# A change to a kernel

A Trainium2 kernel in raw Bass. Each change is traced through the code before it is run; then its result is given, and at the end why.

## The inputs

From the reference program:

~~~python
D_MODEL = 1024
BATCH = 1
SEQ = 256
DEPTH = 2
CHUNK = 64
EPS = 1e-6
N_BRANCHES = 2
D_CONV = D_MODEL
CONV_KERNEL = 31
D_POOL = D_MODEL
POOL_WINDOWS = (2, 4, 8, 16)
N_POOL_GROUPS = len(POOL_WINDOWS)
POOL_GROUP = D_POOL // N_POOL_GROUPS
D_IN = 2 * D_CONV + D_POOL + N_BRANCHES * D_MODEL
N_MOD = 6
PEER_HEADS = 8
PEER_NKEYS = 128
PEER_EXPERTS = PEER_NKEYS * PEER_NKEYS
PEER_DKEY = 256
PEER_DHALF = PEER_DKEY // 2
PEER_TOPK = 16
PEER_BLOCK = 128
kernel_name = "hybrid_gated_conv_pool_peer_encoder"
_drawn_inputs = setup_inputs
def setup_inputs(seed: int = 0) -> dict:
    key = jax.random.key(seed)
    ks = jax.random.split(key, 24)
    f32 = jnp.float32
    L, D = DEPTH, D_MODEL
    nrm = lambda k, shape, s: jax.random.normal(k, shape, f32) * s
    return {
        "x": nrm(ks[0], (BATCH, SEQ, D), 1.0),
        "c": nrm(ks[1], (BATCH, D), 1.0),
        "ada_w": nrm(ks[2], (L, D, N_MOD * D), 0.5 * D ** -0.5),
        "ada_b": nrm(ks[3], (L, N_MOD * D), 0.02),
        "norm1_g": 1.0 + nrm(ks[4], (L, D), 0.05),
        "w_in": nrm(ks[5], (L, D, D_IN), D ** -0.5),
        "b_in": nrm(ks[6], (L, D_IN), 0.02),
        "conv_w": nrm(ks[7], (L, CONV_KERNEL, D_CONV), CONV_KERNEL ** -0.5),
        "conv_b": nrm(ks[8], (L, D_CONV), 0.02),
        "conv_ln_g": 1.0 + nrm(ks[9], (L, D_CONV), 0.05),
        "conv_ln_b": nrm(ks[10], (L, D_CONV), 0.02),
        "w_conv_out": nrm(ks[11], (L, D_CONV, D), D_CONV ** -0.5),
        "pool_w": nrm(ks[12], (L, N_POOL_GROUPS, POOL_GROUP, POOL_GROUP), POOL_GROUP ** -0.5),
        "pool_scale": 0.5 + nrm(ks[13], (L, D_POOL), 0.1),
        "w_out": nrm(ks[14], (L, D, D), D ** -0.5),
        "b_out": nrm(ks[15], (L, D), 0.02),
        "norm2_g": 1.0 + nrm(ks[16], (L, D), 0.05),
        "peer_wq": nrm(ks[17], (L, D, PEER_HEADS * PEER_DKEY), D ** -0.5),
        "peer_keys": nrm(ks[18], (L, PEER_HEADS, 2, PEER_NKEYS, PEER_DHALF), PEER_DHALF ** -0.5),
        "peer_u": nrm(ks[19], (L, PEER_EXPERTS, D), D ** -0.5),
        "peer_v": nrm(ks[20], (L, PEER_EXPERTS, D), 1.0),
        "final_g": 1.0 + nrm(ks[21], (D,), 0.05),
    }
def setup_inputs(seed=0):
    import zlib
    import numpy as np
    out = dict(_drawn_inputs(seed))
    spreads = {}
    factors = {'b_in': 3.423, 'conv_b': 2.781, 'conv_ln_b': 3.377}
    for name, (base, spread) in spreads.items():
        noise = np.random.default_rng([zlib.crc32(name.encode()), seed]).standard_normal(out[name].shape)
        drawn = base * np.exp(spread * noise) if base else spread * noise
        out[name] = __import__('jax').numpy.asarray(drawn.astype(out[name].dtype))
    for name, factor in factors.items():
        out[name] = (out[name] * factor).astype(out[name].dtype)
    return out
~~~

## The kernel

This version passes the check below. Parts that the changes do not touch are left out, as marked.

~~~python
import numpy as np
import concourse.bass as bass
from concourse import mybir
from concourse.alu_op_type import AluOpType as ALU
from contextlib import ExitStack
F32 = mybir.dt.float32
F32R = mybir.dt.float32r
U32 = mybir.dt.uint32
ACT = mybir.ActivationFunctionType
AX = mybir.AxisListType
P = 128
D = 1024
T = 256
DEPTH = 2
KD = D // P
KP = 3
KV = KD - KP
TT = T // P
TAPS = 31
PADC = TAPS - 1
WINDOWS = (2, 4, 8, 16)
PADP = 16
HEADS = 8
HP = 2 * HEADS
NKEYS = 128
TOPK = 16
CHUNKS = NKEYS
EPS = 1e-6
NEG = -3.0e38
SLOTS = 4
SLOT = 2048
SEC = 1024
NB = SEC // SLOTS
CPS = 2
CSEC = SLOTS * CPS
USECS = CHUNKS // CSEC
N_ADA, N_IN = 6, 5
S_ADA01 = 0
S_X = 2
S_CO = 10
S_OUT = 11
S_Y = 12
S_Q1 = 14
S_U = 15
S_V = S_U + USECS
N_SEC = S_V + USECS
W_IN, W_CO, W_OUT, W_Q, N_W = 0, 16, 24, 32, 48
X_SECTIONS = ((("in", 0), ("in", 1), ("ada", 8), ("ada", 9)),
# ... lines 49 to 55 left out
Y_SECTIONS = ((("ada", 20), ("ada", 21), ("q", 0), ("q", 1)),
              (("q", 2), ("q", 3), ("ada", 22), ("ada", 23)))
Y_PLACE = {block: (S_Y + i, s) for i, slots in enumerate(Y_SECTIONS) for s, block in enumerate(slots)}
X_PLACE = {block: (S_X + i, s) for i, slots in enumerate(X_SECTIONS) for s, block in enumerate(slots)}
def place(n):
    if n < W_CO:
        return X_PLACE["in", n // 2]
    if n < W_Q:
        return (S_CO if n < W_OUT else S_OUT), n % 8 // 2
    if n < W_Q + KD:
        return Y_PLACE["q", (n - W_Q) // 2]
    return S_Q1, n % 8 // 2
V_N1, V_BIN, V_CB, V_LG, V_LB, V_PS, V_BO, V_N2 = 0, 8, 48, 56, 64, 72, 80, 88
ROWS_A = 96
V_ADAB, V_C, V_FG = ROWS_A, ROWS_A + 48, ROWS_A + 56
ROWS_B = 64
NVEC = ROWS_A + ROWS_B
M_SH1, M_SC1, M_G1, M_SH2, M_SC2, M_G2 = (KD * i for i in range(6))
TG = 4
NTG = T // TG
TB = 8
TV = 2
def build(nc, x, c, ada_w, ada_b, norm1_g, w_in, b_in, conv_w, conv_b, conv_ln_g, conv_ln_b, w_conv_out,
          pool_w, pool_scale, w_out, b_out, norm2_g, peer_wq, peer_keys, peer_u, peer_v, final_g, out):
    ctx = ExitStack()
    with ctx:
        def sb(name, shape, dt=F32, stack=ctx):
            return stack.enter_context(nc.sbuf_tensor(name, shape, dt))
        def sem(name):
            return ctx.enter_context(nc.semaphore(name))
        ring = sb("ring", [P, SLOTS, SLOT])
        x_t = sb("x_t", [P, KD, T])
        ident = sb("ident", [P, P])
        mean_w = sb("mean_w", [P, P])
        iota = sb("iota", [P, P])
        vecs = sb("vecs", [P, DEPTH * NVEC])
        lv = sb("lv", [P, NVEC])
        st_hi = sb("st_hi", [P, 2, D], F32R)
        st_lo = sb("st_lo", [P, 2, D], F32R)
        c_act = sb("c_act", [P, KD])
        mod = sb("mod", [P, 6 * KD])
# ... lines 97 to 99 left out
        eps = sb("eps", [P, 1])
        ones = sb("ones", [P, 1])
        own = sb("own", [P, 2, TB * TG])
        ps = ctx.enter_context(nc.psum_tensor("ps", [P, 8, 512], F32))
        def tile(j):
            return ps[:, j % 4, 0:T]
        def co_tile(j):
            return ps[:, 4 + j % 2, 0:T]
        def pair(j):
            return ps[:, j // 2, (j % 2) * T:(j % 2 + 1) * T]
        def weight_tile(s, j):
            return ring[:, s, :].rearrange("p (k n) -> p k n", k=KD)[:, :, (j % 2) * P:(j % 2 + 1) * P]
        def by_group(v):
            return v.rearrange("p (k n) -> p k n", k=KD)
# ... lines 114 to 116 left out
        h = sb("h", [P, KD, T], stack=mix)
        sq = sb("sq", [P, KD, T], stack=mix)
        scaled = sb("scaled", [P, KD, T], stack=mix)
        u_pad = sb("u_pad", [P, KD, PADC + T], stack=mix)
        conv = sb("conv", [P, KD, T], stack=mix)
        p_pad = sb("p_pad", [P, KD, PADP + T], stack=mix)
        y_parts = ExitStack()
        y_hi = sb("y_hi", [P, KD, T], F32R, stack=y_parts)
        y_lo = sb("y_lo", [P, KD, T], F32R, stack=y_parts)
        y_parts.close()
        win_a = sb("win_a", [P, KD, PADP + T], stack=mix)
        win_b = sb("win_b", [P, KD, PADP + T], stack=mix)
        gate_a, gate_b, q_t = gates_q[:, 0:KD, :], gates_q[:, KD:2 * KD, :], gates_q
        pool_out = sb("pool_out", [P, KD, T], stack=mix)
        val_y = sb("val_y", [P, KD, T], stack=mix)
        keys_n = scaled[:, :, :].rearrange("p k (a n) -> p (k a) n", a=2)
        xn = val_y
        tap_p = scaled[:, 0:2 * KP, :].rearrange("p (b k) t -> p b k t", b=2)
        ada_acc = [v.rearrange("p k t -> p (k t)")[:, at:at + SEC] for v, at in (
            (pool_out, 0), (pool_out, SEC), (pool_out, 0), (pool_out, SEC), (val_y, 0), (u_pad, 0))]
        pw = sb("pw", [P, KD, 2 * P], stack=mix)
        cw_n = sb("cw_n", [124, 2, P], stack=mix)
        cw = sb("cw", [P, 2 * 124], stack=mix)
        root = sb("root", [P, T], stack=mix)
        rs = sb("rs", [P, T], stack=mix)
        rows = sb("rows", [P, 2 * DEPTH, P], stack=mix)
        mix.close()
        gs = sb("gs", [P, CHUNKS * T])
        idx_t = sb("idx_t", [P, 3, T])
        part = ExitStack()
# ... lines 147 to 154 left out
        R0 = 96 * T
        def tail(at, n, dt=F32):
            v = gs[:, R0 + at:R0 + at + n]
            return v if dt is F32 else v.bitcast(dt)
# ... lines 159 to 179 left out
        ring_full = [sem(f"ring_full{s}") for s in range(SLOTS)]
# ... lines 181 to 184 left out
        out_done = sem("out_done")
        consts_ready = sem("consts_ready")
        start_mm = sem("start_mm")
        vecs_ready = sem("vecs_ready")
        c_ready = sem("c_ready")
        x_ready = sem("x_ready")
        setup_mm = sem("setup_mm")
        setup_ready = sem("setup_ready")
        rs_ready = sem("rs_ready")
        xn_ready = sem("xn_ready")
        h_hi_ready = sem("h_hi_ready")
        ada_part = sem("ada_part")
        ada_mm = sem("ada_mm")
        w_hi = sem("w_hi")
        w_lo = sem("w_lo")
        part_mm = sem("part_mm")
        glu_ready = sem("glu_ready")
        tap_ready = sem("tap_ready")
        tap_added = sem("tap_added")
        sqc_ready = sem("sqc_ready")
        sq2_ready = sem("sq2_ready")
        sum_ready = sem("sum_ready")
        x_hi_ready = sem("x_hi_ready")
        y_out = sem("y_out")
        mod_ready = sem("mod_ready")
        sq_ready = sem("sq_ready")
        mean_mm = sem("mean_mm")
        root_ready = sem("root_ready")
        scaled_ready = sem("scaled_ready")
        h_ready = sem("h_ready")
# ... lines 215 to 254 left out
        def kview(w):
            return w.rearrange("l (k p) n -> l p k n", p=P)
# ... lines 257 to 260 left out
        pw_v = pool_w.rearrange("l g (k p) d -> l p (g k) d", p=P)
        def slot_done(eng, s, l, section, i=0):
            eng.wait_ge(slot_read[s], (l * N_SEC + i) + (section + 2))
        passed = sem("passed")
        def wait_alone(eng, semaphore, value):
            eng.wait_ge(semaphore, value)
            eng.sem_inc(passed, 1)
        block = ctx.enter_context(nc.Block())
        @block.sync
        def _(sp):
            sp.dma_start(val_y[:, :, :].rearrange("p (a k) t -> p a (k t)", a=TT),
                         x[0].rearrange("(a p) d -> p a d", p=P)).then_inc(x_in, 16)
            def load(l, first, i, s, dst, src):
                sp.wait_ge(slot_read[s], (l * N_SEC + i) + (first + 1))
                sp.dma_start(dst, src).then_inc(ring_full[s], 16)
            def stream(l, first, count, source):
                with sp.Fori(0, count) as i:
                    for s in range(SLOTS):
                        load(l, first, i, s, *source(i, s))
            def columns(l, w):
                return lambda i, s: (ring[:, s, :].rearrange("p (k n) -> p k n", k=KD),
                                     w[l, :, :, bass.ds(i * SEC + s * NB, NB)])
            def experts(l, w):
                return lambda i, s: (ring[:, s, :].rearrange("p (c d) -> p c d", c=CPS),
                                     w[l, :, bass.ds(i * CSEC + s * CPS, CPS), :])
            with sp.Fori(0, DEPTH) as l:
                def plain(first, w, section):
                    for s in range(SLOTS):
                        load(l, first, 0, s, *columns(l, w)(section, s))
# ... lines 290 to 309 left out
        def _(pool):
# ... lines 311 to 321 left out
            with pool.Fori(0, DEPTH) as l:
# ... lines 323 to 328 left out
                for tap in range(1, TAPS):
                    pool.wait_ge(tap_ready, l * TAPS + (tap + 1))
                    pool.tensor_tensor(conv[:, KV:KD, :], conv[:, KV:KD, :], tap_p[:, tap % 2, :, :],
                                       ALU.add).then_inc(tap_added, 1)
                    pool.drain()
                wait_alone(pool, z_out, l * (N_IN * KD) + (4 + 3 * KD))
                pool.drain()
                def window(dst, src, g, lo, shift):
                    k = 2 * g
                    end = PADP + T
                    pool.tensor_tensor(dst[:, k:KD, lo:end], src[:, k:KD, lo:end],
                                       src[:, k:KD, lo - shift:end - shift], ALU.add)
                    pool.drain()
# ... lines 342 to 364 left out
                def away_rows(i, n):
                    pool.wait_ge(hot2_ready, (l * NTG + i * TB) + (n + 1))
                    pool.tensor_tensor(
                        away[:, n % 2, :, :], iota[:, :].unsqueeze(1).broadcast_to([P, TG, P]),
                        idx_t[:, 2, bass.ds(i * (TB * TG) + n * TG, TG)].unsqueeze(2).broadcast_to([P, TG, P]),
                        ALU.subtract).then_inc(away_ready, 1)
                def weight_turn(i, last=False):
                    for n in range(TB):
                        if not (last and n == TB - 1):
                            away_rows(i, n + 1)
                        pool.wait_ge(hot1_eq, (l * NTG + i * TB) + (n + 1))
                        pool.tensor_tensor(
                            hot1[:, n % 2, TV:TG, :], hot1[:, n % 2, TV:TG, :],
                            idx_t[:, 1, bass.ds(i * (TB * TG) + n * TG + TV, TG - TV)].unsqueeze(2).broadcast_to(
                                [P, TG - TV, P]), ALU.mult).then_inc(hot1_weighted, 1)
# ... lines 380 to 384 left out
        def _(act):
            for l in range(DEPTH):
                at = 0
                for w, n in ((norm1_g, 8), (b_in, 40), (conv_b, 8), (conv_ln_g, 8), (conv_ln_b, 8),
                             (pool_scale, 8), (b_out, 8), (norm2_g, 8)):
                    act.dma_start(rows[at:at + n, 2 * l, :], w[l].rearrange("(r p) -> r p", p=P)).then_inc(rows_in, 16)
                    at += n
                act.dma_start(rows[0:48, 2 * l + 1, :], ada_b[l].rearrange("(r p) -> r p", p=P)).then_inc(rows_in, 16)
                act.dma_start(rows[48:56, 2 * l + 1, :], c[0].rearrange("(r p) -> r p", p=P)).then_inc(rows_in, 16)
                act.dma_start(rows[56:64, 2 * l + 1, :], final_g.rearrange("(r p) -> r p", p=P)).then_inc(rows_in, 16)
            act.sem_inc(z_out, 4)
            act.sem_inc(hot2_ready, 2)
            act.sem_inc(s_act, 2)
            act.sem_inc(ut_hi, 2)
            act.wait_ge(vecs_ready, 1)
            act.activation(c_act[:, :], vecs[:, V_C:V_C + KD], ACT.Silu).then_inc(c_ready, 1)
            def norm_root(l, n, per):
                act.activation(sq[:, :, :], x_t[:, :, :], ACT.Square).then_inc(sq_ready, 1)
                act.wait_ge(mean_mm, l * per + n)
                act.activation(root[:, :], ps[:, 6, 0:T], ACT.Sqrt, bias=eps[:, 0:1]).then_inc(root_ready, 1)
            def tap_product(l, tap):
                if tap == 0:
                    act.wait_ge(glu_ready, l * KD + KD)
                for k in range(KV, KD if tap < TAPS else KV):
                    w, u = cw[:, tap * KD + k:tap * KD + k + 1], u_pad[:, k, tap:tap + T]
                    if tap == 0:
                        last = act.activation(conv[:, k, :], u, ACT.Identity, bias=lv[:, V_CB + k:V_CB + k + 1], scale=w)
                    else:
                        if k == KV and tap > 2:
                            act.wait_ge(tap_added, l * (TAPS - 1) + (tap - 2))
                        last = act.activation(tap_p[:, tap % 2, k - KV, :], u, ACT.Copy, scale=w)
                    if k == KD - 1:
                        last.then_inc(tap_ready, 1)
            def square(l, j):
                act.wait_ge(x_sum, l * KD + (j + 1))
                act.activation(sq[:, j, :], x_t[:, j, :], ACT.Square).then_inc(sq2_ready, 1)
            def round_w(l, n):
                section, s = place(n)
                if n % 2 == 0:
                    act.wait_ge(ring_full[s], l * (N_SEC * 16) + (section + 1) * 16)
                act.wait_ge(part_mm, l * N_W + (n + 1))
                act.activation(by_group(st_hi[:, n % 2, :]), weight_tile(s, n), ACT.Copy).then_inc(w_hi, 1)
            with act.Fori(0, DEPTH) as l:
                act.wait_ge(x_ready, l + 1)
                for i in range(2):
                    act.dma_start(cw_n[:, i, :], cw_v[l, 124 * i:124 * i + 124, :]).then_inc(small_in, 16)
                for i in range(2):
                    act.dma_start(keys_n[:, KD * i:KD * (i + 1), :],
                                  keys_v[l, :, KD * i:KD * (i + 1), :]).then_inc(small_in, 16)
                act.dma_start(pw[:, :, :], pw_v[l]).then_inc(small_in, 16)
                norm_root(l, 1, 3)
                round_w(l, 0)
                round_w(l, 1)
                act.wait_ge(mod_ready, l * 3 + 1)
                act.wait_ge(xn_ready, l + 1)
                for k in range(KD):
                    act.activation(h_hi[:, k, :], xn[:, k, :], ACT.Identity, bias=mod[:, M_SH1 + k:M_SH1 + k + 1],
                                   scale=amp[:, 0, k:k + 1]).then_inc(h_hi_ready, 1)
                act.wait_ge(h_ready, l * KD + KD)
                for i, (dst, func) in enumerate(((val_y, ACT.Identity), (sq, ACT.Sigmoid), (p_pad, ACT.Identity),
                                                 (gate_a, ACT.Sigmoid), (gate_b, ACT.Sigmoid))):
                    for j in range(KD):
                        n = i * KD + j
# ... lines 448 to 455 left out
                        act.activation(o, tile(j), func,
                                       bias=lv[:, V_BIN + n:V_BIN + n + 1]).then_inc(z_out, 1)
                        if n >= W_CO:
                            for tap in (2 * (n - W_CO), 2 * (n - W_CO) + 1):
                                tap_product(l, tap)
                for k in range(KD):
                    act.wait_ge(cen_ready, l * KD + (k + 1))
                    act.activation(sq[:, k, :], conv[:, k, :], ACT.Square).then_inc(sqc_ready, 1)
                round_w(l, W_CO)
                act.wait_ge(mean_mm, l * 3 + 2)
                act.activation(root[:, :], ps[:, 6, 0:T], ACT.Sqrt, bias=eps[:, 0:1]).then_inc(root_ready, 1)
                for k in range(KD):
                    act.wait_ge(scaled_ready, l * (2 * KD) + (k + 1))
                    act.activation(conv[:, k, :], scaled[:, k, :], ACT.Silu, bias=lv[:, V_LB + k:V_LB + k + 1],
                                   scale=lv[:, V_LG + k:V_LG + k + 1]).then_inc(conv_act, 1)
                for n in range(W_CO + 1, W_OUT + 1):
                    round_w(l, n)
                act.wait_ge(mod_ready, l * 3 + 2)
                for j in range(KD):
# ... lines 475 to 477 left out
                    act.activation(scaled[:, j, :], tile(j), ACT.Identity, bias=g1b[:, j:j + 1],
                                   scale=mod[:, M_G1 + j:M_G1 + j + 1]).then_inc(res_ready, 1)
                    if j:
                        square(l, j - 1)
                square(l, KD - 1)
                round_w(l, W_Q)
                round_w(l, W_Q + 1)
                act.wait_ge(mean_mm, l * 3 + 3)
                act.activation(root[:, :], ps[:, 6, 0:T], ACT.Sqrt, bias=eps[:, 0:1]).then_inc(root_ready, 1)
                for k in range(KD):
                    act.wait_ge(scaled_ready, l * (2 * KD) + (KD + k + 1))
                    act.activation(h_hi[:, k, :], scaled[:, k, :], ACT.Identity,
                                   bias=mod[:, M_SH2 + k:M_SH2 + k + 1]).then_inc(h_hi_ready, 1)
                for j in range(HP):
                    if 0 < j < HP - 1:
                        round_w(l, W_Q + j + 1)
                    act.wait_ge(part_mm, l * N_W + (W_Q + j + 3))
                    act.activation(q_t[:, j, :], tile(j), ACT.Copy).then_inc(q_out, 1)
                act.wait_ge(score_mm, l * TT + 2)
                act.activation(scores[:, HP * P:2 * HP * P].rearrange("p (b n) -> p b n", n=512),
                               ps[:, 4:8, :], ACT.Copy).then_inc(score_a, 1)
                def round_u(sec, n):
                    sec, n = sec + n // CSEC, n % CSEC
                    cc, b = sec * CSEC + n, n % 2
                    if b == 0:
                        act.wait_ge(ut_mm, (l * (CHUNKS // 2) + sec * (CSEC // 2)) + (n // 2 + 1))
                    else:
                        slot_done(act, n // CPS, l, S_U, sec)
                    act.wait_ge(s_mm, (l * CHUNKS + cc) + 1)
                    act.activation(st_hi[:, b, :].rearrange("p (a n) -> p a n", a=2),
                                   ps[:, 2 * b:2 * b + 2, :], ACT.Copy).then_inc(ut_hi, 1)
                def gelu(cc, b):
                    act.wait_ge(s_mm, (l * CHUNKS + cc) + 3)
                    act.activation(gs[:, bass.ds(cc * T, T)], ps[:, 4 + b, 0:T], ACT.Gelu).then_inc(s_act, 1)
                def u_section(i, last=False):
                    for n in range(CSEC):
                        if not (last and n == CSEC - 1):
                            round_u(i, n + 1)
                        gelu(i * CSEC + n, n % 2)
# ... lines 517 to 524 left out
                with act.Fori(0, NTG // TB) as i:
                    for n in range(TB):
# ... lines 527 to 530 left out
                        act.wait_ge(w_mm, (l * NTG + i * TB) + (n + 1))
                        act.activation(hot2[:, b, :, :], away[:, b, :, :], ACT.Relu, bias=1.0,
                                       scale=-1.0).then_inc(hot2_ready, 1)
                act.wait_ge(w_used, l * NTG + (NTG + 2))
                with act.Fori(0, USECS) as i:
                    for n in range(CSEC):
                        b = n % 2
                        if n % CPS == 0:
                            act.wait_ge(ring_full[n // CPS], (l * N_SEC + i) * 16 + (S_V + 1) * 16)
                        act.wait_ge(pv_mm, (l * CHUNKS + i * CSEC) + (n + 1))
                        act.activation(st_hi[:, b, :], ring[:, n // CPS, b * D:(b + 1) * D], ACT.Copy)
                        act.activation(p_hi[:, b, :], gs[:, bass.ds(i * (CSEC * T) + n * T, T)],
                                       ACT.Copy).then_inc(v_hi_ready, 1)
                act.wait_ge(pv_mm, l * CHUNKS + (CHUNKS + 2))
                act.activation(o_sb[:, 0, :].rearrange("p (a n) -> p a n", a=2), ps[:, 0:2, :], ACT.Copy).then_inc(o_a, 1)
            act.wait_ge(x_ready, DEPTH + 1)
            norm_root(0, 3 * DEPTH + 1, 0)
            act.wait_ge(o_mm, DEPTH + 1)
            act.activation(o_sb[:, 0, :].rearrange("p (a n) -> p a n", a=2), ps[:, 0:2, :], ACT.Copy).then_inc(fin_ready, 1)
        @block.vector
        def _(dve):
            dve.sem_inc(ut_lo, 2)
            dve.sem_inc(w_used, 2)
            dve.wait_ge(start_mm, 1)
            for l in range(DEPTH):
                dve.tensor_copy(vecs[:, l * NVEC:l * NVEC + ROWS_A], ps[:, 2 * l, 0:ROWS_A])
                last = dve.tensor_copy(vecs[:, l * NVEC + ROWS_A:(l + 1) * NVEC], ps[:, 2 * l + 1, 0:ROWS_B])
            last.then_inc(vecs_ready, 1)
            dve.wait_ge(start_mm, 2)
            dve.tensor_copy(x_t[:, :, :].rearrange("p (b c) t -> p b (c t)", c=2), ps[:, 4:8, :]).then_inc(x_ready, 1)
            def norm_scale(l, n, gain):
                dve.wait_ge(root_ready, n)
                dve.reciprocal(rs[:, :], root[:, :])
                dve.drain()
                for k in range(KD):
                    dve.scalar_tensor_tensor(scaled[:, k, :], x_t[:, k, :], gain(k), rs[:, :], ALU.mult,
                                             ALU.mult).then_inc(scaled_ready, 1)
            wait_alone(dve, c_ready, 1)
            with dve.Fori(0, DEPTH) as l:
                dve.wait_ge(x_ready, l + 1)
                dve.tensor_copy(lv[:, :], vecs[:, bass.ds(l * NVEC, NVEC)])
                dve.memset(u_pad[:, :, 0:PADC], 0.0)
                def ada_steps(section, s, dst, ks=range(KD)):
                    o = dst.rearrange("p (s n) -> p s n", s=2)
                    for k in ks:
                        w = ring[:, s:s + 2, k * NB:(k + 1) * NB]
                        if k == 0:
                            dve.wait_ge(ring_full[s], l * (N_SEC * 16) + (section + 1) * 16)
                            dve.wait_ge(ring_full[s + 1], l * (N_SEC * 16) + (section + 1) * 16)
                            last = dve.tensor_scalar(o, w, c_act[:, 0:1], None, ALU.mult)
                        else:
                            dve.drain()
                            last = dve.scalar_tensor_tensor(o, w, c_act[:, k:k + 1], o, ALU.mult, ALU.add)
                        if k == KD - 1:
                            last.then_inc(slot_read[s], 1)
                            dve.drain().then_inc(slot_read[s + 1], 1)
                            dve.drain().then_inc(ada_part, 1)
                def ada_half(a, q):
                    acc = ada_acc[a]
                    return acc[:, q * 2 * NB:(q + 1) * 2 * NB]
                def ada_between(n, at, section, s, dst):
                    if at <= n < at + 4:
                        ada_steps(section, s, dst, (2 * (n - at), 2 * (n - at) + 1))
                def rest_w(n):
                    section, s = place(n)
                    dve.wait_ge(w_hi, l * N_W + (n + 1))
                    dve.tensor_tensor(by_group(st_lo[:, n % 2, :]), weight_tile(s, n),
                                      by_group(st_hi[:, n % 2, :]).bitcast(F32),
                                      ALU.subtract).then_inc(slot_read[s] if n % 2 else w_lo, 1)
                def take_mod(a0, a1):
                    dve.wait_ge(ada_mm, l * (2 * N_ADA) + 2 * a1)
                    dve.tensor_tensor(mod[:, a0 * KD:a1 * KD], ps[:, 7, a0 * KD:a1 * KD],
                                      lv[:, V_ADAB + a0 * KD:V_ADAB + a1 * KD], ALU.add)
                    dve.drain()
                ada_steps(S_ADA01, 0, ada_half(0, 0))
                ada_steps(S_ADA01, 2, ada_half(0, 1))
                ada_steps(S_ADA01 + 1, 0, ada_half(1, 0))
                dve.wait_ge(root_ready, l * 3 + 1)
                dve.reciprocal(rs[:, :], root[:, :]).then_inc(rs_ready, 1)
                ada_steps(S_ADA01 + 1, 2, ada_half(1, 1))
                dve.wait_ge(setup_mm, l + 1)
                dve.tensor_copy(cw[:, :], ps[:, 4, 0:2 * 124])
                dve.tensor_copy(keys_t[:, :, :].rearrange("p (b c) n -> p b (c n)", c=4), ps[:, 0:4, :]).then_inc(setup_ready, 1)
                take_mod(0, 2)
                dve.scalar_tensor_tensor(amp[:, 0, :], mod[:, M_SC1:M_SC1 + KD], 1.0, lv[:, V_N1:V_N1 + KD], ALU.add,
                                         ALU.mult).then_inc(mod_ready, 1)
                dve.drain()
                rest_w(0)
                dve.wait_ge(xn_ready, l + 1)
                for k in range(KD):
                    dve.tensor_scalar(h[:, k, :], xn[:, k, :], amp[:, 0, k:k + 1],
                                      mod[:, M_SH1 + k:M_SH1 + k + 1], ALU.mult, ALU.add).then_inc(h_ready, 1)
                dve.drain()
                for k in range(KD):
                    dve.wait_ge(h_hi_ready, l * (2 * KD) + (k + 1))
                    last = dve.tensor_tensor(h_lo[:, k, :], h[:, k, :], h_hi[:, k, :].bitcast(F32), ALU.subtract)
                last.then_inc(x_lo_ready, 1)
                for n in range(W_CO):
                    if n:
                        rest_w(n)
                    ada_between(n, 1, *X_PLACE["ada", 8], ada_half(2, 0))
                    ada_between(n, 9, *X_PLACE["ada", 10], ada_half(2, 1))
                for j in range(KD):
                    dve.wait_ge(z_out, l * (N_IN * KD) + (4 + KD + j + 1))
                    dve.tensor_tensor(u_pad[:, j, PADC:PADC + T], val_y[:, j, :], sq[:, j, :], ALU.mult).then_inc(glu_ready, 1)
                dve.drain()
                for k in range(KV):
# ... lines 638 to 649 left out
                for k in range(KV):
                    dve.scalar_tensor_tensor(conv[:, k, :], u_pad[:, k, TAPS - 1:TAPS - 1 + T],
                                             cw[:, (TAPS - 1) * KD + k:(TAPS - 1) * KD + k + 1], conv[:, k, :],
                                             ALU.mult, ALU.add).then_inc(conv_ready, 1)
                ada_steps(*X_PLACE["ada", 18], ada_half(4, 1), (3, 4))
                dve.wait_ge(cen_mm, l + 1)
                for k in range(KD):
                    dve.tensor_tensor(conv[:, k, :], conv[:, k, :], ps[:, 5, 0:T], ALU.subtract).then_inc(cen_ready, 1)
                ada_steps(*X_PLACE["ada", 18], ada_half(4, 1), (5, 6, 7))
                dve.wait_ge(root_ready, l * 3 + 2)
                dve.reciprocal(rs[:, :], root[:, :])
                dve.drain()
# ... lines 662 to 690 left out
                dve.scalar_tensor_tensor(amp[:, 1, :], mod[:, M_SC2:M_SC2 + KD], 1.0, lv[:, V_N2:V_N2 + KD],
                                         ALU.add, ALU.mult).then_inc(mod_ready, 1)
                for j in range(KD):
                    if j + 1 < KD:
                        rest_w(W_OUT + j + 1)
                    dve.wait_ge(res_ready, l * KD + (j + 1))
                    dve.tensor_tensor(x_t[:, j, :], x_t[:, j, :], scaled[:, j, :], ALU.add).then_inc(x_sum, 1)
                ada_steps(*Y_PLACE["ada", 20], ada_half(5, 0))
                rest_w(W_Q)
# ... lines 700 to 714 left out
                def rest_u(cc, b):
                    dve.wait_ge(ut_hi, (l * CHUNKS + cc) + 3)
                    dve.tensor_tensor(st_lo[:, b, :].rearrange("p (a n) -> p a n", a=2), ps[:, 2 * b:2 * b + 2, :],
                                      st_hi[:, b, :].bitcast(F32).rearrange("p (a n) -> p a n", a=2),
                                      ALU.subtract).then_inc(ut_lo, 1)
                def top8(values, at):
                    dve.max(best_v[:, at:at + 8], values)
                    dve.drain()
                    dve.max_index(best_i[:, at:at + 8], best_v[:, at:at + 8], values)
                def without(values, spare):
                    dve.match_replace(out=spare, in_to_replace=best_v[:, 0:8], in_values=values, imm_value=NEG)
                    dve.drain()
# ... lines 727 to 800 left out
                def own_rows(first, n):
                    dve.drain()
                    dve.tensor_copy(own[:, :, 0:n], idx_t[:, 0:2, bass.ds(first, n)])
                    dve.drain()
                def hot_rows(n):
                    dve.tensor_tensor(
                        hot1[:, n % 2, TV:TG, :], iota[:, :].unsqueeze(1).broadcast_to([P, TG - TV, P]),
                        own[:, 0, n * TG + TV:(n + 1) * TG].unsqueeze(2).broadcast_to([P, TG - TV, P]),
                        ALU.is_equal).then_inc(hot1_eq, 1)
                    for k in range(TV):
                        t = n * TG + k
                        last = dve.tensor_scalar(hot1[:, n % 2, k, :], iota[:, :], own[:, 0, t:t + 1],
                                                 own[:, 1, t:t + 1], ALU.is_equal, ALU.mult)
                    last.then_inc(hot1_ready, 1)
                def weigh(g, b):
                    dve.wait_ge(w_mm, (l * NTG + g) + 3)
                    acts = gs[:, :].rearrange("p (c t) -> p t c", t=T)[:, bass.ds(g * TG, TG), :]
                    dve.tensor_tensor(acts, acts, ps[:, b, :].rearrange("p (t c) -> p t c", t=TG),
                                      ALU.mult).then_inc(w_used, 1)
# ... lines 820 to 851 left out
            norm_scale(0, 3 * DEPTH + 1, lambda k: vecs[:, V_FG + k:V_FG + k + 1])
            dve.wait_ge(o_mm, DEPTH + 1)
            dve.tensor_copy(o_sb[:, 1, :].rearrange("p (a n) -> p a n", a=2), ps[:, 2:4, :]).then_inc(fin_ready, 1)
        @block.tensor
        def _(pe):
# ... lines 857 to 862 left out
            pe.wait_ge(consts_ready, 1)
            pe.wait_ge(rows_in, 16 * 11 * DEPTH)
            for l in range(DEPTH):
                pe.transpose(ps[:, 2 * l, 0:ROWS_A], rows[0:ROWS_A, 2 * l, :], ident[0:ROWS_A, 0:ROWS_A])
# ... lines 867 to 870 left out
            def to_channels(src):
                for k in range(KD):
                    for a in range(TT):
                        last = pe.transpose(ps[:, 4 + k // 2, (k % 2) * T + a * P:(k % 2) * T + (a + 1) * P],
                                            src[:, a, k * P:(k + 1) * P], ident[:, :])
                return last
            to_channels(xin).then_inc(start_mm, 1)
            pe.wait_ge(c_ready, 1)
            def mean_of(src, bank, before=lambda k: None, first=0):
                for k in range(KD):
                    before(k)
                    last = pe.matmul(ps[:, bank, 0:T], mean_w[:, :], src[:, (first + k) % KD, :], start=(k == 0),
                                     stop=(k == KD - 1))
                return last
            def ada_sum(l, a, halves=(0, 1)):
                acc = ada_acc[a]
                for q in halves:
                    pe.wait_ge(ada_part, l * (2 * N_ADA) + (2 * a + q + 1))
                    for j in range(q * KD // 2, (q + 1) * KD // 2):
                        last = pe.matmul(ps[:, 7, a * KD + j:a * KD + j + 1], acc[:, j * P:(j + 1) * P], ones[:, 0:1],
                                         start=True, stop=True)
                    last.then_inc(ada_mm, 1)
            def split_tile(l, n, before=None, x_hi=h_hi, x_lo=h_lo, out=None, hi_ready=None, between=lambda: None):
                b, (section, s) = n % 2, place(n)
                out = tile(n) if out is None else out
                pe.wait_ge(w_hi, l * N_W + (n + 1))
                if before:
                    before()
                for k in range(KD):
                    if n in (0, W_CO, W_OUT, W_Q):
                        hi_ready(k)
                    pe.matmul(out, st_hi[:, b, k * P:(k + 1) * P], x_hi[:, k, :], start=(k == 0), stop=False)
                if b:
                    slot_done(pe, s, l, section)
                else:
                    pe.wait_ge(w_lo, l * (N_W // 2) + (n // 2 + 1))
                for k in range(KD):
                    pe.matmul(out, st_lo[:, b, k * P:(k + 1) * P], x_hi[:, k, :], start=False, stop=False)
                between()
                pe.wait_ge(x_lo_ready, l * 4 + (1 if n < W_CO else 2 if n < W_OUT else 3 if n < W_Q else 4))
                for k in range(KD):
                    last = pe.matmul(out, st_hi[:, b, k * P:(k + 1) * P], x_lo[:, k, :], start=False,
                                     stop=(k == KD - 1))
                last.then_inc(part_mm, 1)
            with pe.Fori(0, DEPTH) as l:
                pe.wait_ge(sq_ready, l + 1)
                mean_of(sq, 6).then_inc(mean_mm, 1)
                pe.wait_ge(small_in, l * (5 * 16) + 5 * 16)
                for j in range(HP):
                    pe.transpose(ps[:, j // 4, (j % 4) * P:(j % 4 + 1) * P], keys_n[:, j, :], ident[:, :])
                for i in range(2):
                    last = pe.transpose(ps[:, 4, i * 124:(i + 1) * 124], cw_n[:, i, :], ident[0:124, 0:124])
                last.then_inc(setup_mm, 1)
                ada_sum(l, 0)
                ada_sum(l, 1)
                pe.wait_ge(setup_ready, l + 1)
                for n in range(W_CO):
                    split_tile(l, n, lambda: pe.wait_ge(z_out, l * (N_IN * KD) + (n + 1)),
                               hi_ready=lambda k: pe.wait_ge(h_hi_ready, l * (2 * KD) + (k + 1)))
                ada_sum(l, 2)
                pe.wait_ge(h_ready, l * KD + KD)
                for n in range(W_CO, N_IN * KD):
                    section, s = X_PLACE["in", n // 2]
                    if n % 2 == 0:
                        pe.wait_ge(ring_full[s], l * (N_SEC * 16) + (section + 1) * 16)
                    pe.wait_ge(z_out, l * (N_IN * KD) + (n + 1))
                    for k in range(KD):
                        at = k * NB + n % 2 * P
                        last = pe.matmul(tile(n), ring[:, s, at:at + P], h[:, k, :], start=(k == 0), stop=(k == KD - 1))
                    if n % 2:
                        last.then_inc(slot_read[s], 1)
# ... lines 942 to 944 left out
                mean_of(conv, 5, lambda k: k < KP or pe.wait_ge(conv_ready, l * KV + (k - KP + 1)), KV).then_inc(cen_mm, 1)
                mean_of(sq, 6, lambda k: pe.wait_ge(sqc_ready, l * KD + (k + 1))).then_inc(mean_mm, 1)
                pe.wait_ge(pooled_ready, l + 1)
                pe.wait_ge(z_out, l * (N_IN * KD) + (N_IN * KD + 4))
# ... lines 949 to 957 left out
                def bank_of(sem_, n, banks):
                    return (lambda: pe.wait_ge(sem_, l * KD + (n % KD - banks + 1))) if n % KD >= banks else None
                for n in range(W_CO, W_OUT):
                    split_tile(l, n, bank_of(y_out, n, 2), out=co_tile(n), between=lambda: n == W_CO and ada_sum(l, 4, (1,)),
# ... lines 962 to 966 left out
                pe.wait_ge(sum_ready, l + 1)
                pe.matmul(ps[:, 6, 0:T], mean_w[:, :], sq[:, 0, :], start=True, stop=True).then_inc(mean_mm, 1)
                for n in range(HP):
                    split_tile(l, W_Q + n, (lambda: pe.wait_ge(q_out, l * HP + (n - 3))) if n >= 4 else None,
                               hi_ready=lambda k: pe.wait_ge(h_hi_ready, l * (2 * KD) + (KD + k + 1)))
                pe.wait_ge(mod_ready, l * 3 + 2)
# ... lines 973 to 981 left out
                def turn_u(sec, n):
                    sec, n = sec + n // CSEC, n % CSEC
                    cc, b, s = sec * CSEC + n, n % 2, n // CPS
                    if n % CPS == 0:
                        pe.wait_ge(ring_full[s], (l * N_SEC + sec) * 16 + (S_U + 1) * 16)
                    pe.wait_ge(ut_hi, (l * CHUNKS + cc) + 1)
                    pe.wait_ge(ut_lo, (l * CHUNKS + cc) + 1)
                    for k in range(KD):
                        last = pe.transpose(ps[:, 2 * b + k // 4, (k % 4) * P:(k % 4 + 1) * P],
                                            ring[:, s, b * D + k * P:b * D + (k + 1) * P], ident[:, :])
                    last.then_inc(slot_read[s] if b == CPS - 1 else ut_mm, 1)
                def use_u(sec, n):
                    cc, b = sec * CSEC + n, n % 2
                    o = ps[:, 4 + b, 0:T]
                    pe.wait_ge(s_act, (l * CHUNKS + cc) + 1)
                    pe.wait_ge(ut_hi, (l * CHUNKS + cc) + 3)
                    for k in range(KD):
                        pe.matmul(o, st_hi[:, b, k * P:(k + 1) * P], h_hi[:, k, :], start=(k == 0), stop=False)
                        pe.matmul(o, st_hi[:, b, k * P:(k + 1) * P], h_lo[:, k, :], start=False, stop=False)
                    pe.wait_ge(ut_lo, (l * CHUNKS + cc) + 3)
                    for k in range(KD):
                        last = pe.matmul(o, st_lo[:, b, k * P:(k + 1) * P], h_hi[:, k, :], start=False, stop=(k == KD - 1))
                    last.then_inc(s_mm, 1)
                def u_section(i, last=False):
                    for n in range(CSEC):
                        if not (last and n == CSEC - 1):
                            turn_u(i, n + 1)
                        use_u(i, n)
# ... lines 1010 to 1031 left out
                pe.wait_ge(w_used, l * NTG + (NTG + 2))
                def v_section(i, first=False, final=False):
                    for n in range(CSEC):
                        b = n % 2
# ... lines 1036 to 1056 left out
                to_channels(o_sb).then_inc(o_mm, 1)
            pe.wait_ge(sq_ready, DEPTH + 1)
            mean_of(sq, 6).then_inc(mean_mm, 1)
            for k in range(KD):
                pe.wait_ge(scaled_ready, DEPTH * 2 * KD + k + 1)
                for a in range(TT):
                    last = pe.transpose(ps[:, 2 * a + k // 4, (k % 4) * P:(k % 4 + 1) * P],
                                        scaled[:, k, a * P:(a + 1) * P], ident[:, :])
            last.then_inc(o_mm, 1)
_INS = ["x", "c", "ada_w", "ada_b", "norm1_g", "w_in", "b_in", "conv_w", "conv_b", "conv_ln_g", "conv_ln_b",
        "w_conv_out", "pool_w", "pool_scale", "w_out", "b_out", "norm2_g", "peer_wq", "peer_keys", "peer_u",
        "peer_v", "final_g"]
def kernel(**inputs):
# ... lines 1070 to 1073 left out
    for name in _INS:
        a = np.ascontiguousarray(inputs[name])
        arrays[f"in_{name}"] = a
        args.append(nc.dram_tensor(f"in_{name}", a.shape, mybir.dt.from_np(a.dtype), kind="ExternalInput").ap())
    args.append(nc.dram_tensor("out_x", (1, T, D), F32, kind="ExternalOutput").ap())
# ... lines 1079 to 1082 left out
~~~

## The check

Each version is built for the chip and then run in the instruction-level simulator with its race detector on. The run must end, and the outputs must be finite and agree with the reference within bounds. A version can fail by a data race, a semaphore race, a deadlock, NaN or inf, wrong values, a read of memory that it has not written, or a refusal by the build. The simulator fills memory that was never written with NaN and refuses most reads of bytes that still belong to an earlier tile.

## Change 1, to the kernel above

~~~diff
--- before.py
+++ after.py
@@ -71,6 +71,7 @@
 ROWS_B = 64
 NVEC = ROWS_A + ROWS_B
 M_SH1, M_SC1, M_G1, M_SH2, M_SC2, M_G2 = (KD * i for i in range(6))
+KA = 3
 TG = 4
 NTG = T // TG
 TB = 8
@@ -131,6 +132,8 @@
         val_y = sb("val_y", [P, KD, T], stack=mix)
         keys_n = scaled[:, :, :].rearrange("p k (a n) -> p (k a) n", a=2)
         xn = val_y
+        ada_prod = [w[:, :, :].rearrange("p k t -> p (k t)")[:, 0:KA * 2 * NB].rearrange("p (k s n) -> p k s n", k=KA, s=2)
+                    for w in (win_a, win_b)]
         tap_p = scaled[:, 0:2 * KP, :].rearrange("p (b k) t -> p b k t", b=2)
         ada_acc = [v.rearrange("p k t -> p (k t)")[:, at:at + SEC] for v, at in (
             (pool_out, 0), (pool_out, SEC), (pool_out, 0), (pool_out, SEC), (val_y, 0), (u_pad, 0))]
@@ -194,6 +197,7 @@
         xn_ready = sem("xn_ready")
         h_hi_ready = sem("h_hi_ready")
         ada_part = sem("ada_part")
+        ada_prod_ready = sem("ada_prod_ready")
         ada_mm = sem("ada_mm")
         w_hi = sem("w_hi")
         w_lo = sem("w_lo")
@@ -398,10 +402,7 @@
             act.sem_inc(ut_hi, 2)
             act.wait_ge(vecs_ready, 1)
             act.activation(c_act[:, :], vecs[:, V_C:V_C + KD], ACT.Silu).then_inc(c_ready, 1)
-            def norm_root(l, n, per):
-                act.activation(sq[:, :, :], x_t[:, :, :], ACT.Square).then_inc(sq_ready, 1)
-                act.wait_ge(mean_mm, l * per + n)
-                act.activation(root[:, :], ps[:, 6, 0:T], ACT.Sqrt, bias=eps[:, 0:1]).then_inc(root_ready, 1)
+            act.drain()
             def tap_product(l, tap):
                 if tap == 0:
                     act.wait_ge(glu_ready, l * KD + KD)
@@ -424,15 +425,31 @@
                     act.wait_ge(ring_full[s], l * (N_SEC * 16) + (section + 1) * 16)
                 act.wait_ge(part_mm, l * N_W + (n + 1))
                 act.activation(by_group(st_hi[:, n % 2, :]), weight_tile(s, n), ACT.Copy).then_inc(w_hi, 1)
+            def ada_products(l, a, q):
+                h, s = 2 * a + q, 2 * q
+                for slot in (s, s + 1):
+                    act.wait_ge(ring_full[slot], l * (N_SEC * 16) + (S_ADA01 + a + 1) * 16)
+                if h >= 2:
+                    act.wait_ge(ada_mm, l * (2 * N_ADA) + (h - 1))
+                for k in range(KD - KA, KD):
+                    last = act.activation(ada_prod[h % 2][:, k - KD + KA, :, :], ring[:, s:s + 2, k * NB:(k + 1) * NB],
+                                          ACT.Copy, scale=c_act[:, k:k + 1])
+                last.then_inc(ada_prod_ready, 1)
             with act.Fori(0, DEPTH) as l:
                 act.wait_ge(x_ready, l + 1)
+                ada_products(l, 0, 0)
                 for i in range(2):
                     act.dma_start(cw_n[:, i, :], cw_v[l, 124 * i:124 * i + 124, :]).then_inc(small_in, 16)
                 for i in range(2):
                     act.dma_start(keys_n[:, KD * i:KD * (i + 1), :],
                                   keys_v[l, :, KD * i:KD * (i + 1), :]).then_inc(small_in, 16)
                 act.dma_start(pw[:, :, :], pw_v[l]).then_inc(small_in, 16)
-                norm_root(l, 1, 3)
+                act.activation(sq[:, :, :], x_t[:, :, :], ACT.Square).then_inc(sq_ready, 1)
+                ada_products(l, 0, 1)
+                act.wait_ge(mean_mm, l * 3 + 1)
+                act.activation(root[:, :], ps[:, 6, 0:T], ACT.Sqrt, bias=eps[:, 0:1]).then_inc(root_ready, 1)
+                ada_products(l, 1, 0)
+                ada_products(l, 1, 1)
                 round_w(l, 0)
                 round_w(l, 1)
                 act.wait_ge(mod_ready, l * 3 + 1)
@@ -544,7 +561,9 @@
                 act.wait_ge(pv_mm, l * CHUNKS + (CHUNKS + 2))
                 act.activation(o_sb[:, 0, :].rearrange("p (a n) -> p a n", a=2), ps[:, 0:2, :], ACT.Copy).then_inc(o_a, 1)
             act.wait_ge(x_ready, DEPTH + 1)
-            norm_root(0, 3 * DEPTH + 1, 0)
+            act.activation(sq[:, :, :], x_t[:, :, :], ACT.Square).then_inc(sq_ready, 1)
+            act.wait_ge(mean_mm, 3 * DEPTH + 1)
+            act.activation(root[:, :], ps[:, 6, 0:T], ACT.Sqrt, bias=eps[:, 0:1]).then_inc(root_ready, 1)
             act.wait_ge(o_mm, DEPTH + 1)
             act.activation(o_sb[:, 0, :].rearrange("p (a n) -> p a n", a=2), ps[:, 0:2, :], ACT.Copy).then_inc(fin_ready, 1)
         @block.vector
@@ -570,7 +589,7 @@
                 dve.wait_ge(x_ready, l + 1)
                 dve.tensor_copy(lv[:, :], vecs[:, bass.ds(l * NVEC, NVEC)])
                 dve.memset(u_pad[:, :, 0:PADC], 0.0)
-                def ada_steps(section, s, dst, ks=range(KD)):
+                def ada_steps(section, s, dst, ks=range(KD), shared=None):
                     o = dst.rearrange("p (s n) -> p s n", s=2)
                     for k in ks:
                         w = ring[:, s:s + 2, k * NB:(k + 1) * NB]
@@ -581,7 +600,10 @@
                         else:
                             dve.drain()
                             last = dve.scalar_tensor_tensor(o, w, c_act[:, k:k + 1], o, ALU.mult, ALU.add)
-                        if k == KD - 1:
+                        if k == (KD - 1 if shared is None else KD - KA - 1):
+                            if shared is not None:
+                                wait_alone(dve, ada_prod_ready, l * 4 + shared)
+                                last = dve.drain()
                             last.then_inc(slot_read[s], 1)
                             dve.drain().then_inc(slot_read[s + 1], 1)
                             dve.drain().then_inc(ada_part, 1)
@@ -602,16 +624,18 @@
                     dve.tensor_tensor(mod[:, a0 * KD:a1 * KD], ps[:, 7, a0 * KD:a1 * KD],
                                       lv[:, V_ADAB + a0 * KD:V_ADAB + a1 * KD], ALU.add)
                     dve.drain()
-                ada_steps(S_ADA01, 0, ada_half(0, 0))
-                ada_steps(S_ADA01, 2, ada_half(0, 1))
-                ada_steps(S_ADA01 + 1, 0, ada_half(1, 0))
+                ada_steps(S_ADA01, 0, ada_half(0, 0), range(KD - KA), shared=1)
+                ada_steps(S_ADA01, 2, ada_half(0, 1), range(KD - KA), shared=2)
+                ada_steps(S_ADA01 + 1, 0, ada_half(1, 0), range(KD - KA), shared=3)
                 dve.wait_ge(root_ready, l * 3 + 1)
                 dve.reciprocal(rs[:, :], root[:, :]).then_inc(rs_ready, 1)
-                ada_steps(S_ADA01 + 1, 2, ada_half(1, 1))
+                ada_steps(S_ADA01 + 1, 2, ada_half(1, 1), range(KD - KA), shared=4)
                 dve.wait_ge(setup_mm, l + 1)
                 dve.tensor_copy(cw[:, :], ps[:, 4, 0:2 * 124])
                 dve.tensor_copy(keys_t[:, :, :].rearrange("p (b c) n -> p b (c n)", c=4), ps[:, 0:4, :]).then_inc(setup_ready, 1)
                 take_mod(0, 2)
+                dve.tensor_tensor(mod[:, 0:2 * KD], mod[:, 0:2 * KD], ps[:, 5, 0:2 * KD], ALU.add)
+                dve.drain()
                 dve.scalar_tensor_tensor(amp[:, 0, :], mod[:, M_SC1:M_SC1 + KD], 1.0, lv[:, V_N1:V_N1 + KD], ALU.add,
                                          ALU.mult).then_inc(mod_ready, 1)
                 dve.drain()
@@ -885,6 +909,14 @@
             def ada_sum(l, a, halves=(0, 1)):
                 acc = ada_acc[a]
                 for q in halves:
+                    if a < 2:
+                        pe.wait_ge(ada_prod_ready, l * 4 + (2 * a + q + 1))
+                        prod = ada_prod[q].rearrange("p k s n -> p k (s n)")
+                        for j in range(KD // 2):
+                            at = a * KD + q * KD // 2 + j
+                            for k in range(KA):
+                                pe.matmul(ps[:, 5, at:at + 1], prod[:, k, j * P:(j + 1) * P], ones[:, 0:1],
+                                          start=(k == 0), stop=(k == KA - 1))
                     pe.wait_ge(ada_part, l * (2 * N_ADA) + (2 * a + q + 1))
                     for j in range(q * KD // 2, (q + 1) * KD // 2):
                         last = pe.matmul(ps[:, 7, a * KD + j:a * KD + j + 1], acc[:, j * P:(j + 1) * P], ones[:, 0:1],
@@ -913,6 +945,7 @@
                                      stop=(k == KD - 1))
                 last.then_inc(part_mm, 1)
             with pe.Fori(0, DEPTH) as l:
+                ada_sum(l, 0, (0,))
                 pe.wait_ge(sq_ready, l + 1)
                 mean_of(sq, 6).then_inc(mean_mm, 1)
                 pe.wait_ge(small_in, l * (5 * 16) + 5 * 16)
@@ -921,7 +954,7 @@
                 for i in range(2):
                     last = pe.transpose(ps[:, 4, i * 124:(i + 1) * 124], cw_n[:, i, :], ident[0:124, 0:124])
                 last.then_inc(setup_mm, 1)
-                ada_sum(l, 0)
+                ada_sum(l, 0, (1,))
                 ada_sum(l, 1)
                 pe.wait_ge(setup_ready, l + 1)
                 for n in range(W_CO):
~~~

### Trace

1. Hunks in order.
 - `KA = 3` is a new constant.
 - `ada_prod` is two views on `win_a` and `win_b`, shape [128, 3, 2, 256].
 - `ada_prod_ready` is a new semaphore.
 - `norm_root` is removed and `act.drain()` follows the `c_act` write.
 - `ada_products` on ACT reads ring slots and writes `ada_prod`. It is called four times a layer, and the norm's square and root are inlined there and at the tail.
 - `ada_steps` gains `shared`. DVE does k 0..4 of sections 0 and 1, then waits for ACT before freeing the slots.
 - `mod[:, 0:16]` gains an add of `ps[:, 5, 0:16]`.
 - `ada_sum` for a<2 adds matmuls into bank 5. Half (0,0) moves to the top of PE's layer.

2. Shapes. `win_a` flattened is 8*272 = 2176 elements, and the view takes 3*2*256 = 1536, which fits. The ACT write takes `ring[:, s:s+2, k*256:(k+1)*256]`, [128,2,256], into `[:, k-5, :, :]`, also [128,2,256], with k = 5, 6, 7 mapping to 0, 1, 2. DVE runs `range(KD - KA)`, k = 0..4. Together that is 0..7, each once. `ACT.Copy` with a [P,1] `scale` is the form that `tap_p` uses, and the Trainium skill says the scale may be a per-partition pointer operand. `h` inside `ada_products` is a local integer, and the tensor `h` is not used there.

3. Columns in PE. `prod[:, k, j*128:(j+1)*128]`, j = 0..3, covers 512 columns in (s n) order. The accumulator is viewed as "(s n)" by DVE, and `ada_half` places half q at 512*q. The destination `at = a*8 + q*4 + j`: a=0,q=0 gives 0..3; a=0,q=1 gives 4..7; a=1,q=1 gives 12..15. Bank 7 uses `a*KD + j` with j from q*4, the same numbers. All sixteen columns that DVE reads are written.

4. Do the start flags in bank 5 lose a sum? Each column has k=0 start, k=1, then k=2 stop, before the next column starts. The skill on PSUM says a `first_mm` clears bits over the bank, not data. A finished column keeps its data, and no group is left open when the next start comes. The interleaved bank 7 matmuls are in another bank.

5. Is bank 5 free when PE writes at the layer's top? Its last users are `to_channels(...)`, writing banks 4 to 7, and DVE's copy out of `ps[:, 4:8, :]`, which signals `x_ready` (printed for the first layer; the per-layer one is in left-out lines). PE used to wait `sq_ready` first; now it waits `ada_prod_ready >= l*4 + 1`. ACT raises that only after `act.wait_ge(x_ready, l + 1)`. So the copy is complete by then. Bank 7 is written only after `ada_part`, which DVE raises after its own wait on `x_ready`.

6. Bank 5 against its reader. DVE's added `tensor_tensor` follows `take_mod(0, 2)`, with `wait_ge(ada_mm, l*12 + 4)`. The fourth increment sits on a bank 7 matmul issued after all bank 5 matmuls, and the skill says MATMULs complete in program order. PE may already run `split_tile` on banks 0..3 by then, since `setup_ready` comes earlier; `tile(j)` uses `j % 4`, not 5. The next printed bank 5 writes, `mean_of(conv, 5, ...)` and `co_tile`, come after `h_ready`, which DVE raises after the add. The add has one PSUM input, and `take_mod` ends with a drain, so `mod` is settled; a second drain precedes `amp`.

7. Semaphores for layer 0. ACT calls set `ada_prod_ready` to 1, 2, 3, 4; DVE waits 1..4 with `shared`; PE waits 2a+q+1 = 1, 2, 3, 4. Layer 1 has 5..8, as `l * 4` gives. Only ACT increments it. `ada_mm`: call h=2 waits 1, h=3 waits 2, base 12 a layer, two increments for each of six a. h=2 overwrites `win_a`, read for h=0, and ada_mm=1 covers those reads; h=3 likewise for `win_b`.

8. Does the cycle close on itself? ACT: product 1, DMAs, square, product 2, `mean_mm`, root, product 3 (ada_mm 1), product 4 (ada_mm 2). PE: half 0 (product 1, part 1), mean, transposes (`small_in`), half 1 (product 2, part 2), halves 2 and 3. DVE: part 1 after product 1, part 2 after product 2, part 3 after product 3, then `root_ready`, then part 4 after product 4. PE's half 0 needs only product 1 and DVE's first step, both without PE, so the mean follows. Product 4 needs ada_mm 2, which needs `small_in`, from DMAs already issued by ACT. Every wait points to an earlier event.

9. Ring release. SP reloads a slot on `slot_read`. DVE raises it after `wait_alone(dve, ada_prod_ready, ...)` and a drain, so ACT's reads are complete: the increment is on the third activation, and the skill calls ACT strict FIFO. The count remains one per slot per section: `last.then_inc(slot_read[s], 1)` fires only at k = 4 when shared, or k = 7 otherwise. ACT waits `ring_full` at `(S_ADA01 + a + 1) * 16`: sections 0 and 1, slots 2q and 2q+1, the same values as DVE's. Section 1 slots 0,1 reload after part 1, with no dependence on later products.

10. Is `c_act` visible to ACT's own scale reads? The skill warns that a same-engine read after write can be stale without a wait; `act.drain()` stands between. `c_act` lies outside `mix` and is written once.

11. Who else touches the `win_a` and `win_b` bytes? They overlay `y_hi`/`y_lo` and lie under `gs`. In layer 1 ACT writes after `x_ready` 2, which comes after the last expert matmuls and the transposes of `o_sb`, and so after the readers of `gs`. Within a layer, the pool's `window` calls follow `wait_alone(pool, z_out, l*40 + 28)`; z_out values come from ACT after PE tiles issued after all `ada_sum` for a<2, so PE's reads of the products are finished. Could the pool touch these buffers earlier? Lines 323 to 328 are left out; the printed window writes start at `lo`, after that wait, and no printed line shows an earlier one.

12. Removed code. `norm_root`'s square, wait and root all reappear: `mean_mm` at `l*3 + 1` and at `3*DEPTH + 1`, equal to the old arguments. No wait was dropped. ACT's root write of layer l still follows `x_ready`, as before. `rs_ready` keeps its place in DVE.

13. Weighing. Numerically the split is a regrouped fp32 sum of eight terms, a tiny change. The riskiest new access is the early PE write to bank 5 at the layer's top, closed by `pe.wait_ge(ada_prod_ready, l * 4 + (2 * a + q + 1))` through ACT's `x_ready` wait. The remaining doubt is an unseen early pool write into the window buffers. The forecast is that it passes.

Verdict before the run: it passes the check (chance of passing: 88 in 100).

### Result

The version passed the check.

## Why change 1 passed

A near version failed with a data race:

~~~text
RaceCondition: Single-core race (core 0)
READ(c_act) without proper synchronization with prior op WRITE(c_act) which is Activation instruction #23, but this READ is only synchronized with Activation instructions through #0.
Prior Instruction I-1050 : ACT Activation wait:S[vecs_ready]>=1 out=[dt.float32@c_act_set:[[8, 128], [1, 8]]] in=[dt.float32@vecs_set+144:[[320, 128], [1, 8]], 0, 1, 0] func=ActivationFunctionType.Silu  update:S[c_ready]++1
[cut]
~~~

From that version to this one:

~~~diff
--- before.py
+++ after.py
@@ -403,4 +403,5 @@
             act.wait_ge(vecs_ready, 1)
             act.activation(c_act[:, :], vecs[:, V_C:V_C + KD], ACT.Silu).then_inc(c_ready, 1)
+            act.drain()
             def tap_product(l, tap):
                 if tap == 0:
@@ -602,5 +603,5 @@
                         if k == (KD - 1 if shared is None else KD - KA - 1):
                             if shared is not None:
-                                dve.wait_ge(ada_prod_ready, l * 4 + shared)
+                                wait_alone(dve, ada_prod_ready, l * 4 + shared)
                                 last = dve.drain()
                             last.then_inc(slot_read[s], 1)
@@ -634,4 +635,6 @@
                 dve.tensor_copy(keys_t[:, :, :].rearrange("p (b c) n -> p b (c n)", c=4), ps[:, 0:4, :]).then_inc(setup_ready, 1)
                 take_mod(0, 2)
+                dve.tensor_tensor(mod[:, 0:2 * KD], mod[:, 0:2 * KD], ps[:, 5, 0:2 * KD], ALU.add)
+                dve.drain()
                 dve.scalar_tensor_tensor(amp[:, 0, :], mod[:, M_SC1:M_SC1 + KD], 1.0, lv[:, V_N1:V_N1 + KD], ALU.add,
                                          ALU.mult).then_inc(mod_ready, 1)
@@ -911,11 +914,12 @@
                         prod = ada_prod[q].rearrange("p k s n -> p k (s n)")
                         for j in range(KD // 2):
+                            at = a * KD + q * KD // 2 + j
                             for k in range(KA):
-                                pe.matmul(ps[:, 7, a * KD + q * KD // 2 + j:a * KD + q * KD // 2 + j + 1],
-                                          prod[:, k, j * P:(j + 1) * P], ones[:, 0:1], start=(k == 0), stop=False)
+                                pe.matmul(ps[:, 5, at:at + 1], prod[:, k, j * P:(j + 1) * P], ones[:, 0:1],
+                                          start=(k == 0), stop=(k == KA - 1))
                     pe.wait_ge(ada_part, l * (2 * N_ADA) + (2 * a + q + 1))
                     for j in range(q * KD // 2, (q + 1) * KD // 2):
                         last = pe.matmul(ps[:, 7, a * KD + j:a * KD + j + 1], acc[:, j * P:(j + 1) * P], ones[:, 0:1],
-                                         start=(a >= 2), stop=True)
+                                         start=True, stop=True)
                     last.then_inc(ada_mm, 1)
             def split_tile(l, n, before=None, x_hi=h_hi, x_lo=h_lo, out=None, hi_ready=None, between=lambda: None):
~~~

The easiest place to break was ACT's new read of its own result. `act.activation(c_act[:, :], ..., ACT.Silu)` is followed, with only waits on `x_ready` and `ring_full` between, neither of which covers that write, by `ada_products`, whose activations take `scale=c_act[:, k:k + 1]`. The added `act.drain()` keeps that right.

The near version lacked that line. Its message names the pair's writer, I-1050, the ACT Silu into `c_act`, and says the READ is "only synchronized with Activation instructions through #0". The reader is cut off; likely it is the first ACT product, since DVE already waits on `c_ready`. The rule comes from the message, and a skill page supports it: a ScalarE accumulator output used as the next op's `scale` operand was measured stale without a semaphore. The FIFO queue alone does not make that write complete before ACT's own later read.

The two versions differ in more lines. In the near version the partial products opened groups in bank 7 column by column with `stop=False`, and the later sums used `start=(a >= 2)`. Each `start` clears the bank's bits, so an earlier column's sum would then be overwritten rather than added to. That fault is not run, since the race stopped first. Here bank 5 holds closed groups and DVE adds them after `take_mod(0, 2)`. The change from `dve.wait_ge` to `wait_alone` has no message of its own.

On a chip. No chip run of this version is shown, and a pass in the simulator leaves that open.

The trace in hindsight. The forecast was right. Step 10 decided it: it asks whether `c_act` is visible to ACT's own scale reads and closes on `act.drain()`, the line whose absence the near run punishes. Step 4 closes the other real risk, with start at k=0 and stop at k=2 per column in bank 5.

Recounted: products 1 to 4 and 5 to 8, `ada_mm` waits 1 and 2 with 12 a layer, 1536 of 2176 elements, `z_out` 40 a layer with wait 28. One sentence of step 6 is false: PE cannot run a `split_tile` matmul before DVE's added `tensor_tensor`, because the first one waits on `h_hi_ready`, which ACT raises only after `mod_ready`, and DVE raises `mod_ready` after the add. The step's conclusion stands without it.

Steps 5 and 11 rested partly on left-out lines (the per-layer `x_ready`, lines 323 to 328); the pass settles, for the checker, the doubt about an early pool write into the window buffers.

To carry over. When ACT starts to read, as a `scale` operand, a tile that ACT itself wrote and only other engines waited for, check for a drain or wait between the write and that read. When products are summed by matmul column by column in one bank, check that each group closes before the next start.
